# A change to a kernel

A Trainium2 kernel in Tile. Each change is traced through the code before it is run; then its result is given, and at the end why.

## The inputs

From the reference program:

~~~python
D_MODEL = 1024
BATCH = 1
SEQ = 1024
DEPTH = 1
DEC_BATCH = 1
DEC_SEQ = 32
PAST_LEN = 512
CHUNK = 64
N_HEADS = 16
HEAD_DIM = 64
ATTN_WIDTH = N_HEADS * HEAD_DIM
CONV_WIDTH = D_MODEL
CONV_K = 31
CONV_HIST = CONV_K - 1
Q_BLOCK = 128
EPS = 1e-6
OFF_Q = 0
OFF_K = OFF_Q + ATTN_WIDTH
OFF_V = OFF_K + ATTN_WIDTH
OFF_F = OFF_V + ATTN_WIDTH
OFF_GA = OFF_F + N_HEADS
OFF_UA = OFF_GA + ATTN_WIDTH
OFF_UB = OFF_UA + CONV_WIDTH
OFF_GB = OFF_UB + CONV_WIDTH
OFF_MA = OFF_GB + CONV_WIDTH
OFF_MB = OFF_MA + D_MODEL
IN_WIDTH = OFF_MB + D_MODEL
kernel_name = "fox_conformer_gated_hybrid_step"
_drawn_inputs = setup_inputs
def setup_inputs(seed: int = 0) -> dict:
    key = jax.random.key(seed)
    ks = jax.random.split(key, 20)
    nrm = lambda k, shape, scale: jax.random.normal(k, shape, jnp.float32) * scale
    return {
        "x_prompt": nrm(ks[0], (BATCH, SEQ, D_MODEL), 1.0),
        "x_sample": nrm(ks[1], (DEC_BATCH, DEC_SEQ, D_MODEL), 1.0),
        "cache_k": nrm(ks[2], (DEPTH, DEC_BATCH, PAST_LEN, N_HEADS, HEAD_DIM), 1.0),
        "cache_v": nrm(ks[3], (DEPTH, DEC_BATCH, PAST_LEN, N_HEADS, HEAD_DIM), 1.0),
        "cache_logf": jax.nn.log_sigmoid(nrm(ks[4], (DEPTH, DEC_BATCH, PAST_LEN, N_HEADS), 1.0) + 2.5),
        "state_conv": nrm(ks[5], (DEPTH, DEC_BATCH, CONV_HIST, CONV_WIDTH), 0.5),
        "norm_g": 1.0 + nrm(ks[6], (DEPTH, D_MODEL), 0.02),
        "w_in": nrm(ks[7], (DEPTH, D_MODEL, IN_WIDTH), D_MODEL ** -0.5),
        "b_f": jax.random.uniform(ks[8], (DEPTH, N_HEADS), jnp.float32, 1.0, 4.0),
        "q_g": 1.0 + nrm(ks[9], (DEPTH, HEAD_DIM), 0.02),
        "k_g": 1.0 + nrm(ks[10], (DEPTH, HEAD_DIM), 0.02),
        "w_dw": nrm(ks[11], (DEPTH, CONV_K, CONV_WIDTH), CONV_K ** -0.5),
        "b_dw": nrm(ks[12], (DEPTH, CONV_WIDTH), 0.02),
        "ln_g": 1.0 + nrm(ks[13], (DEPTH, CONV_WIDTH), 0.02),
        "ln_b": nrm(ks[14], (DEPTH, CONV_WIDTH), 0.02),
        "w_pa": nrm(ks[15], (DEPTH, ATTN_WIDTH, D_MODEL), ATTN_WIDTH ** -0.5),
        "w_pb": nrm(ks[16], (DEPTH, CONV_WIDTH, D_MODEL), CONV_WIDTH ** -0.5),
        "w_out": nrm(ks[17], (DEPTH, D_MODEL, D_MODEL), D_MODEL ** -0.5),
    }
def setup_inputs(seed=0):
    import zlib
    import numpy as np
    out = dict(_drawn_inputs(seed))
    spreads = {}
    factors = {'cache_logf': 6.42, 'q_g': 8.0, 'b_dw': 7.667, 'ln_g': 8.0, 'ln_b': 8.0}
    for name, (base, spread) in spreads.items():
        noise = np.random.default_rng([zlib.crc32(name.encode()), seed]).standard_normal(out[name].shape)
        drawn = base * np.exp(spread * noise) if base else spread * noise
        out[name] = __import__('jax').numpy.asarray(drawn.astype(out[name].dtype))
    for name, factor in factors.items():
        out[name] = (out[name] * factor).astype(out[name].dtype)
    return out
~~~

## The kernel

This version passes the check below. Parts that the changes do not touch are left out, as marked.

~~~python
from contextlib import ExitStack
import numpy as np
import concourse.bass as bass
import concourse.tile as tile
from concourse import mybir
F32 = mybir.dt.float32
F32R = mybir.dt.float32r
BF16 = mybir.dt.bfloat16
AF = mybir.ActivationFunctionType
ALU = mybir.AluOpType
AX = mybir.AxisListType
D = 1024
T = 1024
TS = 32
TT = T + TS
PAST = 512
H = 16
HD = 64
KT = 8
CH = 352
KC = 31
EPS = 1e-6
UW = 30 + T + 30 + TS
CW = T + 30 + TS
LNO = ((0,), (1, 2), (3,), (4, 5), (6,), (7,), ())
LNEXP = "natural_log_exp_and_others"
NFILL = 22
R_U, R_V, R_QK, R_G, R_A = 0.25, 0.17, 0.19, 0.27, 0.12
NWARM = 46
SAT = (2, 6, 10, 14)
SKEYS = PAST + TS
VC = 260
GROUPS = ("ua", "ub", "ga", "ma", "k", "q", "gb", "mb")
OUTW = ("pb", "pa", "out")
WIDX = {(g, f): i * 8 + f for i, g in enumerate(GROUPS + OUTW) for f in range(8)}
V_NG, V_BDW, V_LNG, V_LNB, V_QG, V_KG, V_WDW, V_BF = 0, 8, 16, 24, 32, 33, 34, 282
NV = 298
C_ID, C_CM, C_SM, C_BO, C_KM = 0, 128, 256, 288, 416
NCST = 544
WSP = ((0, 3), (3, 6), (6, 8))
XCH = ((0, 256), (256, 384), (640, 416))
def build(tc, xT, xt, wv, wf, ckT, cv, clT, stT, vec, cst, yT, kT, vO, lfO, cpT, csT):
    nc = tc.nc
    es = ExitStack()
    PS = bass.MemoryType.PSUM
    def pool(name, bufs=1, stack=es, **kw):
        return stack.enter_context(tc.tile_pool(name=name, bufs=bufs, reuse_waits="tile", **kw))
    dram = es.enter_context(tc.tile_pool(name="scr", bufs=1, space=bass.MemoryType.DRAM))
    s_q = dram.tile([2, D, T], F32, name="s_q")
    s_k = dram.tile([2, D, T], F32, name="s_k")
    s_v = dram.tile([8, 128, D], F32, name="s_v")
    s_vs = dram.tile([TS, D], F32, name="s_vs")
    s_aq = dram.tile([H, 8, T], F32, name="s_aq")
    s_ak = dram.tile([H, 8, T], F32, name="s_ak")
    s_cs = dram.tile([H, SKEYS], F32, name="s_cs")
    s_g = {g: dram.tile([8, 128, TT], F32, name=f"s_{g}") for g in ("ma", "mb", "ga", "gb")}
    s_ya = dram.tile([8, 128, TT], F32, name="s_ya")
    s_y = dram.tile([8, 128, TT], F32, name="s_y")
    s_o = dram.tile([8, 128, TT], F32, name="s_o")
    s_m = dram.tile([128, TT], F32, name="s_m")
# ... lines 61 to 63 left out
    mean = lnp.tile([128, TT], F32, name="mean")
    rstd = lnp.tile([128, TT], F32, name="rstd")
    rawp = [wp]
    def f32(ap):
        return ap.bitcast(F32)
    def load_raw(key, offset=2000):
        with tc.high_priority(offset=offset):
            rawp.append(rawp.pop(0))
            raw = rawp[-1].tile([128, KT, 128], F32, name="raw", tag="raw", bufs=1)
            nc.sync.dma_start(raw, wf[WIDX[key]])
        return raw
    def split_w(raw, offset=2000):
        with tc.high_priority(offset=offset):
            wh = wp.tile([128, KT, 128], F32R, name="wh", tag="wh")
            sides["wh"] = nc.scalar.copy(wh, raw)
            wl = wp.tile([128, KT, 128], F32R, name="wl", tag="wl")
            for k0, k1 in WSP:
                nc.gpsimd.tensor_sub(wl[:, k0:k1, :], raw[:, k0:k1, :], f32(wh[:, k0:k1, :]))
        return wh, wl
    def mms(ps, w, rh, rl, sl, kts=range(KT), first=True, last=True):
        wh, wl = w
        n, N = 0, 3 * len(kts)
        for kt in kts:
            for a, b in ((wh, rh), (wl, rh), (wh, rl)):
                nc.tensor.matmul(ps, a[:, kt, :], b(kt, sl), start=(first and n == 0), stop=(last and n == N - 1))
                n += 1
    def csl(c):
        return slice(c * CH, (c + 1) * CH)
    late = []
    chores = []
    sides = {}
    pace = {"tick": 0, "n": 0, "rate": 0.0, "credit": 0.0}
    def later(n, fn):
        pace["n"] += 1
        late.append((pace["tick"] + n, pace["n"], fn))
        late.sort(key=lambda e: e[:2])
    def beat():
# ... lines 101 to 105 left out
        while pace["credit"] >= 0 and (taps or chores):
            if chores:
                cost, fn = chores.pop(0)
                fn()
            else:
                cost = taps.pop(0)() or 1.0
            pace["credit"] -= cost
    plan = []
    split = {}
    def fetch():
        if plan:
            key = plan.pop(0)
            if not plan:
                rawp[:] = [wp]
            split[key] = split_v(key[1]) if key[0] == "v" else split_w(load_raw(key))
    def steps(key, rh, rl, pspool, evac):
        w = split.pop(key) if key in split else split_w(load_raw(key))
        for c in range(3):
            ps = pspool.tile([128, CH], F32, name="pj", tag="pj")
# ... lines 125 to 131 left out
            with tc.high_priority(offset=4000):
                evac(c, csl(c), ps)
            yield True
    def proj(*a):
        for _ in steps(*a):
            pass
    xp = pool("xp")
    xh = xp.tile([128, KT, TT], F32R, name="xh", tag="h")
    xl = xp.tile([128, KT, TT], F32R, name="xl", tag="l")
    X = lambda kt, sl: xh[:, kt, sl]
    XL = lambda kt, sl: xl[:, kt, sl]
    sg = pool("sg")
    def t352(name, bufs):
        return sg.tile([128, CH], F32, name=name, tag=name, bufs=bufs)
# ... lines 146 to 148 left out
    class Banks:
        n = 0
        def tile(self, *a, **k):
            self.n += 1
            return (pq if self.n % 5 == 4 else pjA).tile(*a, **k)
# ... lines 154 to 162 left out
    def pump(n):
        for _ in range(min(n, len(taps))):
            taps.pop(0)()
    PCS = ((0, T, 0), (T + 30, TS, T))
    def shift_of(y):
        shift = cvp.tile([128, TT], F32, name="shift", bufs=1)
        ones = cvp.tile([128, 128], F32R, name="ones", bufs=1)
        nc.gpsimd.memset(f32(ones), 1.0)
        yr = vp.tile([128, CW], F32R, name="yr", bufs=1)
        nc.scalar.copy(yr, y)
        later(5, lambda: shift_sums(ones, yr, shift))
    def shift_sums(ones, yr, shift):
        with tc.high_priority(offset=3000):
            for c in range(3):
                pm = st.tile([128, 512], F32, name="psh", tag="st")
                for a, b in pieces(c * CH, CH):
                    o = slice(b.start - 30, b.stop - 30)
                    nc.tensor.matmul(pm[:, a], ones, yr[:, o], start=True, stop=True)
                nc.scalar.mul(shift[:, csl(c)], pm[:, :CH], 1.0 / 128)
        nc.sync.dma_start(s_m, shift)
        sides["shift"] = shift
        taps[:0] = sums(0)
    def kept(f, y):
        nc.sync.dma_start(s_y[f, :, :T], y[:, :T])
        nc.sync.dma_start(s_y[f, :, T:], y[:, T + 30:])
    def from_shift(f, y):
        shift = sides["shift"]
        for o, n, a in PCS:
            nc.vector.tensor_sub(y[:, o:o + n], y[:, o:o + n], shift[:, a:a + n])
    def into_sums(f, y):
        for o, n, a in PCS:
            if f == 0:
                nc.vector.tensor_copy(mean[:, a:a + n], y[:, o:o + n])
            else:
                nc.vector.tensor_add(mean[:, a:a + n], mean[:, a:a + n], y[:, o:o + n])
        with tc.issue_after(sides["wh"].ins):
            nc.scalar.activation(y, y, AF.Square)
        eng = nc.vector if f == 6 else nc.gpsimd
        for o, n, a in PCS:
            if f == 0:
                eng.tensor_copy(rstd[:, a:a + n], y[:, o:o + n])
            else:
                eng.tensor_add(rstd[:, a:a + n], rstd[:, a:a + n], y[:, o:o + n])
        if f == 7:
            sides["ready"] = True
    def sums(f):
        return [lambda: from_shift(f, sides["y", f]), lambda: into_sums(f, sides["y", f])]
    def conv_taps(f):
        u = us.pop(f)
        def tap(i):
            w = vec_t[:, V_WDW + f * KC + i:V_WDW + f * KC + i + 1]
            if i == 0:
                y = sides["y", f] = cvt[0].tile([128, CW], F32, name="y", tag="y")
                nc.scalar.activation(y, u[:, 0:CW], AF.Identity, bias=vcol(V_BDW, f), scale=w)
                return 0.1
            y = sides["y", f]
            t = nc.vector.scalar_tensor_tensor(y, u[:, i:i + CW], w, y, op0=ALU.mult, op1=ALU.add)
            if f == 7:
                tc.keep_in_program_order(t)
            if i == KC - 1:
                kept(f, y)
        items = [lambda i=i: tap(i) for i in range(KC)]
        if f == 7:
            taps.extend(pend + items)
            pend.clear()
        else:
            taps.extend(items[:4] + pend + items[4:])
            pend[:] = sums(f) if f else []
    def pieces(o, n):
        if o + n <= T:
            return ((slice(0, n), slice(30 + o, 30 + o + n)),)
        return ((slice(0, T - o), slice(30 + o, 30 + T)), (slice(T - o, n), slice(60 + T, 60 + T + TS)))
    def u_tile(f):
        if f > 2:
            pump(len(taps) - 66)
        u = us[f] = cvt[0].tile([128, UW], F32, name="u", tag="u", bufs=3 if f < 7 else 1)
        nc.gpsimd.memset(u[:, 0:30], 0.0)
        nc.sync.dma_start(u[:, 30 + T:60 + T], stT[f])
        return u
    def u_done(f):
        u = us[f]
        nc.sync.dma_start(cpT[f], u[:, T:T + 30])
        nc.sync.dma_start(csT[f], u[:, 62 + T:62 + T + 30])
        conv_taps(f)
    def u_steps(f, pj):
        u = u_tile(f)
        def ev_ub(c, sl, ps):
            for a, b in pieces(c * CH, CH):
                nc.scalar.copy(u[:, b], ps[:, a])
            if c == 2:
                for b in (slice(30, 30 + T), slice(60 + T, 60 + T + TS)):
                    sides["sigmoid"] = nc.scalar.activation(u[:, b], u[:, b], AF.Sigmoid)
        def ev_ua(c, sl, ps):
            for a, b in pieces(c * CH, CH):
                nc.vector.tensor_mul(u[:, b], ps[:, a], u[:, b])
# ... lines 258 to 261 left out
    def u_proj(*a, **k):
        for _ in u_steps(*a, **k):
            pass
    xi = ExitStack()
    xip = pool("xip", 1, stack=xi, side="right")
    vec_t = cp.tile([128, NV], F32, name="vec_t")
    cst_t = xip.tile([128, NCST], F32, name="cst_t")
    xtok = {}
    def load_tok(t):
        r = min(128, TT - 128 * t)
        xtok[t] = xip.tile([128, D], F32, name="xtok", tag="xtok", bufs=9)
        if r < 128:
            nc.gpsimd.memset(xtok[t], 0.0)
        nc.sync.dma_start(xtok[t][:r], xt[128 * t:128 * t + r, :])
    order = ExitStack()
    E = mybir.EngineType
    order.enter_context(tc.manual_schedule(engines={E.PE, E.DVE, E.Activation}))
    raws = [xip.tile([128, KT, 128], F32, name="raw0", tag="raw0", bufs=2) for _ in range(2)]
    with tc.high_priority(offset=9000):
# ... lines 281 to 289 left out
        idle = xip.tile([128, CH], F32R, name="idle")
        nc.vector.memset(f32(idle), 0.0)
        warm = tr.tile([128, 512], F32, name="warm", tag="tr")
        for i in range(NWARM):
            nc.tensor.matmul(warm[:, :256], idle[:, :128], idle[:, :256], start=(i == 0), stop=(i == NWARM - 1))
    def vcol(base, f):
        return vec_t[:, base + f:base + f + 1]
    eps_t = cp.tile([128, 1], F32, name="eps_t")
    nc.vector.memset(eps_t, EPS)
    ident = cp.tile([128, 128], F32, name="ident")
    smask = cp.tile([128, TS], F32, name="smask")
    kmask = cp.tile([128, 128], F32, name="kmask")
    bones = cp.tile([128, 128], F32R, name="bones", tag="ob")
    qg8 = cp.tile([128, 1], F32, name="qg8")
    qs_t = cp.tile([128, 8, TS], F32, name="qs_t")
    ks_t = cp.tile([128, 8, TS], F32, name="ks_t")
    os_t = cp.tile([128, 8, TS], F32, name="os_t")
    rs9 = cp.tile([128, 9], F32, name="rs9")
    cq = cp.tile([128, 4], F32, name="cq")
    nc.vector.memset(rs9, 1.0)
    nc.scalar.preload_act_table_set(LNEXP)
    def newton(out, v, y):
        nc.vector.tensor_mul(out, y, y)
        nc.vector.scalar_tensor_tensor(out, out, -0.5, v, op0=ALU.mult, op1=ALU.mult)
        return nc.vector.scalar_tensor_tensor(out, out, 1.5, y, op0=ALU.add, op1=ALU.mult)
    half = slice(0, D // 2), slice(D // 2, D)
    rows = lambda t: min(128, TT - 128 * t)
    def squares(t, act=True, sl=slice(0, D), acc=None):
        r = rows(t)
        acc = rs9[:r, t:t + 1] if acc is None else acc
        sq = xip.tile([128, D], F32, name="sq", tag="sq", bufs=2)[:r, sl]
        x = xtok[t][:r, sl]
        if act:
            nc.scalar.activation(sq, x, AF.Square, accum_out=acc)
        else:
            nc.vector.scalar_tensor_tensor(sq, x, 1.0, x, op0=ALU.mult, op1=ALU.mult, accum_out=acc)
    def root(t0, nt):
        rs = rs9[:, t0:t0 + nt]
        v, y = [xip.tile([128, 4], F32, name=f"n4{i}", tag=f"n4{i}", bufs=2)[:, :nt] for i in range(2)]
        nc.vector.tensor_scalar(v, rs, 1.0 / D, EPS, op0=ALU.mult, op1=ALU.add)
        nc.scalar.activation(y, v, AF.Ln)
        nc.scalar.activation(y, y, AF.Exp, scale=-0.5)
        return lambda: newton(rs, v, y)
    def scale(t, h, pool=False):
        r = rows(t)
        x, f = xtok[t][:r, half[h]], rs9[:r, t:t + 1]
        if pool:
            nc.gpsimd.tensor_scalar(x, x, f, 1.0, op0=ALU.mult, op1=ALU.mult)
        else:
            nc.vector.tensor_scalar(x, x, f, None, op0=ALU.mult)
    behind = []
    def x_split(c, ws, u, jobs, ahead={}):
        o, n = XCH[c]
        sl = slice(o, o + n)
        pss = [pj.tile([128, 512], F32, name="pj", tag="pj") for _ in range(2)]
        def project(kt):
            for w, ps in zip(ws, pss):
                mms(ps[:, :n], w, X, XL, sl, range(kt, kt + 1), kt == 0, kt == KT - 1)
            if kt == KT - 1:
                for a, b in pieces(o, n):
                    nc.scalar.copy(u[:, b], pss[0][:, a])
                nc.vector.tensor_copy(ua0[:, sl], pss[1][:, :n])
                if c == 2:
                    for o2, n2, a2 in PCS:
                        b = slice(30 + o2, 30 + o2 + n2)
                        nc.scalar.activation(u[:, b], u[:, b], AF.Sigmoid)
                        nc.vector.tensor_mul(u[:, b], ua0[:, a2:a2 + n2], u[:, b])
        for kt in range(KT):
            pt = tr.tile([128, 512], F32, name="ptx", tag="tr") if kt % 3 == 2 else st.tile([128, 512], F32, name="ptx", tag="st")
            for j in range((n + 127) // 128):
                nc.tensor.transpose(pt[:, 128 * j:128 * j + 128],
                                    xtok[o // 128 + j][:, 128 * kt:128 * kt + 128], ident)
            nc.scalar.mul(xh[:, kt, sl], pt[:, :n], vcol(V_NG, kt))
# ... lines 363 to 374 left out
    ua0 = xip.tile([128, TT], F32, name="ua0")
    ws0 = [[xip.tile([128, KT, 128], F32R, name=a, tag=a, bufs=2) for a in ("wh0", "wl0")] for _ in range(2)]
    def high(i, p):
        ks = slice(*WSP[p])
        nc.scalar.copy(ws0[i][0][:, ks, :], raws[i][:, ks, :])
    def low(i, p, eng):
        ks = slice(*WSP[p])
        eng.tensor_sub(ws0[i][1][:, ks, :], raws[i][:, ks, :], f32(ws0[i][0][:, ks, :]))
    part = cp.tile([128, 1], F32, name="part")
    squares(0)
    squares(1, sl=half[0])
    squares(1, False, half[1], part)
    nc.vector.tensor_add(rs9[:, 1:2], rs9[:, 1:2], part)
    step = root(0, 2)
    high(0, 0)
    step()
    scale(0, 0)
    scale(1, 0, True)
    scale(1, 1, True)
    scale(0, 1)
    high(1, 0)
    low(0, 0, nc.vector)
    steps_of = {}
    def rooted(t0, nt):
        steps_of[t0] = root(t0, nt)
    def consts():
        nc.vector.tensor_copy(smask, cst_t[:, C_SM:C_SM + TS])
        nc.vector.tensor_copy(kmask, cst_t[:, C_KM:C_KM + 128])
        nc.vector.tensor_copy(bones, cst_t[:, C_BO:C_BO + 128])
        nc.vector.tensor_scalar(qg8, vec_t[:, V_QG:V_QG + 1], 0.125, None, op0=ALU.mult)
# ... lines 405 to 410 left out
    V, G = nc.vector, nc.gpsimd
    x_split(0, ws0, u0, {
        0: [lambda: low(1, 0, V), lambda: high(0, 1), lambda: low(0, 1, G)],
        1: [lambda: high(1, 1), lambda: low(1, 1, V), lambda: high(0, 2), lambda: low(0, 2, G)],
        2: [lambda: high(1, 2), lambda: low(1, 2, G), lambda: squares(2), lambda: squares(4, False)],
        3: [lambda: squares(3, sl=half[0]), lambda: squares(3, False, half[1], part),
            lambda: V.tensor_add(rs9[:, 3:4], rs9[:, 3:4], part)],
        4: [lambda: rooted(2, 3)],
        5: [lambda: scale(2, 0), lambda: scale(3, 0, True), lambda: scale(4, 0)],
        6: [lambda: scale(3, 1, True), lambda: scale(2, 1)],
        7: [lambda: scale(4, 1)]}, {5: lambda: steps_of[2]()})
    x_split(1, ws0, u0, {
        0: [lambda: squares(5), lambda: squares(6, False)],
        1: [lambda: squares(7)],
        2: [lambda: squares(8), lambda: rooted(5, 4)],
        4: [lambda: steps_of[5](), lambda: scale(5, 0), lambda: scale(6, 0, True)],
        5: [lambda: scale(7, 0), lambda: scale(8, 0), lambda: scale(6, 1, True)],
        6: [lambda: scale(5, 1), lambda: scale(7, 1)],
        7: [lambda: scale(8, 1)]})
# ... lines 430 to 441 left out
    z = zp.tile([128, 9, H], F32, name="z")
# ... lines 443 to 445 left out
    xsm = vp.tile([128, KT, TS], F32, name="xsm", bufs=1)
    nc.vector.tensor_add(xsm, f32(xh[:, :, T:]), f32(xl[:, :, T:]))
    def split_v(c):
        wh2, wl2, raws2 = [], [], []
        for hf in range(2):
            with tc.high_priority(offset=1500):
                raw = vp.tile([128, 4, VC], F32, name="vraw", tag="vraw", bufs=2)
                nc.sync.dma_start(raw, wv[c, :, hf * 4:hf * 4 + 4, :])
                wh = vp.tile([128, 4, VC], F32R, name="vwh", tag="vwh", bufs=4)
                nc.scalar.copy(wh, raw)
                wl = vp.tile([128, 4, VC], F32R, name="vwl", tag="vwl", bufs=4)
                for k in (0, 2):
                    nc.gpsimd.tensor_sub(wl[:, k:k + 2, :], raw[:, k:k + 2, :], f32(wh[:, k:k + 2, :]))
            wh2.append(wh)
            wl2.append(wl)
            raws2.append(raw)
        def running():
            ps = pj.tile([128, 512], F32, name="pjs", tag="pj")
            for n in range(2):
                for j in range(4):
                    nc.tensor.matmul(ps[32 * j:32 * j + 32, :VC], xsm[:, 2 * j + n, :],
                                     raws2[j // 2][:, (2 * j + n) % 4, :], start=(n == 0), stop=(n == 1))
            pace["credit"] -= 1.3
            later(4, lambda: gathered(ps))
        def gathered(ps):
            v4 = vp.tile([TS, 4, VC], F32, name="v4", tag="v4", bufs=1)
            for j in range(4):
                nc.scalar.copy(v4[:, j, :], ps[32 * j:32 * j + 32, :VC])
            vs = vp.tile([TS, VC], F32, name="vs", tag="vs", bufs=1)
            nc.vector.tensor_reduce(vs, v4.rearrange("p j n -> p n j"), axis=AX.X, op=ALU.add)
            nc.vector.tensor_copy(z[:TS, 8, 4 * c:4 * c + 4], vs[:, 256:])
            nc.sync.dma_start(vO[T:, 256 * c:256 * c + 256], vs[:, :256])
            nc.sync.dma_start(s_vs[:, 256 * c:256 * c + 256], vs[:, :256])
# ... lines 479 to 482 left out
    for c in range(4):
# ... lines 484 to 488 left out
            def shifted():
                shift_of(sides["y", 0])
# ... lines 491 to 493 left out
        for t in range(8):
            ps = pj.tile([128, 512], F32, name="pjv", tag="pj")
            n = 0
            for kt in range(KT):
                sl = slice(t * 128, t * 128 + 128)
                wh, wl = wh2[kt // 4][:, kt % 4, :], wl2[kt // 4][:, kt % 4, :]
                for a, b in ((xh[:, kt, sl], wh), (xl[:, kt, sl], wh), (xh[:, kt, sl], wl)):
                    nc.tensor.matmul(ps[:, :VC], a, b, start=(n == 0), stop=(n == 23))
                    n += 1
                beat()
            if t == 2:
                fetch()
            vf = vp.tile([128, 256], F32, name="vf", tag="vf", bufs=6)
            nc.scalar.copy(vf, ps[:, :256])
            nc.scalar.copy(z[:, t, 4 * c:4 * c + 4], ps[:, 256:260])
            nc.sync.dma_start(vO[t * 128:t * 128 + 128, 256 * c:256 * c + 256], vf)
            nc.sync.dma_start(s_v[t, :, 256 * c:256 * c + 256], vf)
    pvw.close()
    fp = pool("fp", 1, stack=pv, side="right")
    NZ = 9 * H
    zf = z.rearrange("p a b -> p (a b)")
    def small(name):
        return fp.tile([128, NZ], F32, name=name, tag=name)
    lf = fp.tile([128, 9, H], F32, name="lf")
    lfs = lf, lf.rearrange("p a b -> p (a b)")
    def log_sigmoid():
        lf, lff = lfs
        az, ee, s2, ac = small("az"), small("ee"), small("s2"), small("ac")
        V = nc.vector
# ... lines 523 to 541 left out
    def forget_sums():
        lfT = fp.tile([H, TT], F32, name="lfT")
        def turned(c):
            pt = tr.tile([128, 512], F32, name="ptr", tag="tr")
            for t in range(4 * c, min(4 * c + 4, 9)):
                r = 128 if t < 8 else TS
                nc.tensor.transpose(pt[:H, (t % 4) * 128:(t % 4) * 128 + r], lf[:r, t, :], ident[:r, :r])
            w = min(512, TT - c * 512)
            chores.append((0.4, lambda: nc.vector.tensor_copy(lfT[:, c * 512:c * 512 + w], pt[:H, :w])))
            if c == 2:
                forget_rows(lfT)
        for c in range(3):
            later(14 * c + 8, lambda c=c: turned(c))
    def forget_rows(lfT):
        on16 = fp.tile([H, T], F32R, name="on16")
        nc.gpsimd.memset(f32(on16), 1.0)
        ls = fp.tile([H, SKEYS], F32, name="ls")
        nc.sync.dma_start(ls[:, :PAST], clT)
        cc = fp.tile([H, T], F32, name="cc")
        csm = fp.tile([H, SKEYS], F32, name="csm")
        ch, cl, nch, ncl = [fp.tile([H, T], F32R, name=n) for n in ("ch", "cl", "nch", "ncl")]
        V = nc.vector
# ... lines 564 to 573 left out
        def out():
            nc.gpsimd.memset(cc, 0.0)
            for dst, rows in ((s_aq, (cc,) * 4 + (on16, on16, ch, cl)), (s_ak, (on16,) * 4 + (nch, ncl, on16, on16))):
                for i, rw in enumerate(rows):
                    nc.sync.dma_start(dst[:, i, :], rw if rw is cc else f32(rw))
            for h in range(H):
                nc.sync.dma_start(cq[32 * (h % 4):32 * (h % 4) + 32, h // 4:h // 4 + 1],
                                  s_cs[h, PAST:].rearrange("(n o) -> n o", o=1))
# ... lines 582 to 584 left out
    def qk(g, f):
        gv, dst, smp = (vec_t[:, V_KG:V_KG + 1], s_k, ks_t) if g == "k" else (qg8, s_q, qs_t)
        qn = tp.tile([128, TT], F32, name="qn", tag="qn")
        def ev(c, sl, ps):
            sqf = tp.tile([128, CH], F32, name="sqf", tag="sqf")
            sqh = tp.tile([128, CH], F32R, name="sqh", tag="sqh", bufs=3)
            sql = tp.tile([128, CH], F32R, name="sql", tag="sql", bufs=3)
            nc.scalar.activation(sqf, ps, AF.Square)
            nc.scalar.copy(sqh, sqf)
            def low():
                nc.vector.tensor_sub(sql, sqf, f32(sqh))
            later(2, low)
            later(11, lambda: root(c, sl, ps, sqh, sql))
        def root(c, sl, ps, sqh, sql):
            pm = st.tile([128, 512], F32, name="pst", tag="st")
            nc.tensor.matmul(pm[:, :CH], bones, sqh, start=True, stop=False)
            nc.tensor.matmul(pm[:, :CH], bones, sql, start=False, stop=True)
            ri = tp.tile([128, CH], F32, name="ri", tag="ri")
            nc.scalar.activation(ri, pm[:, :CH], AF.Ln, bias=eps_t, scale=1.0 / HD)
            nc.scalar.activation(ri, ri, AF.Exp, scale=-0.5)
            def scaled():
                nc.vector.scalar_tensor_tensor(qn[:, sl], ps, gv, ri, op0=ALU.mult, op1=ALU.mult)
                later(6, lambda: out(c))
            later(4, scaled)
        def out(c):
            n = CH if c < 2 else T - 2 * CH
            o = slice(c * CH, c * CH + n)
            qh = tp.tile([128, CH], F32R, name="qh", tag="qh")
            ql = tp.tile([128, CH], F32R, name="ql", tag="ql")
            nc.scalar.copy(qh[:, :n], qn[:, o])
            nc.gpsimd.tensor_sub(ql[:, :n], qn[:, o], f32(qh[:, :n]))
            nc.sync.dma_start(dst[0, f * 128:(f + 1) * 128, o], f32(qh[:, :n]))
            nc.sync.dma_start(dst[1, f * 128:(f + 1) * 128, o], f32(ql[:, :n]))
            if c == 2:
                if g == "k":
                    nc.sync.dma_start(kT[f], qn)
                nc.gpsimd.tensor_scalar(smp[:, f, :], qn[:, T:TT], 1.0, 1.0, op0=ALU.mult, op1=ALU.mult)
        proj((g, f), X, XL, pj, ev)
    def tables_again(last="sigmoid"):
        t = nc.scalar.preload_act_table_set(LNEXP)
        tc.add_manual_dep(t.ins, sides[last].ins.name,
                          mybir.DependencyInfo(mybir.DependencyClass.NoSync, mybir.DependencyReason.DATA),
                          reason="tables behind another's")
        sides["tables"] = t
# ... lines 629 to 641 left out
    def gate_steps(g, f, pj):
        def ev(c, sl, ps):
            t = t352("t", 3)
            if g == "ga":
                sides["silu"] = nc.scalar.activation(t, ps, AF.Silu)
            else:
                nc.scalar.copy(t, ps)
            nc.sync.dma_start(s_g[g][f, :, sl], t)
        return steps((g, f), X, XL, pj, ev)
    class Head:
        def __init__(self, h):
            self.h = h
        def load(self):
            h = self.h
            self.q = [hp.tile([n, T], F32R, name=a, tag=a) for a, n in (("QA", 72), ("QB", 128), ("KA", 72),
                                                                        ("KB", 128))]
            QA, QB, KA, KB = self.q
            hs = slice(64 * h, 64 * h + 64)
            nc.sync.dma_start(f32(QA[0:64]), s_q[0, hs, :])
            nc.sync.dma_start(f32(QA[64:72]), s_aq[h])
# ... lines 662 to 667 left out
            if h % 2 == 0:
                self.V = heads[h + 1].V = hp.tile([128, 8, 128], F32, name="V", tag="V")
# ... lines 670 to 701 left out
    def filler():
        for n in range(NFILL):
            yield from gate_steps(*fills.pop(0), opening if n < 2 else pq)
    class Opening:
        n = 0
        def tile(self, shape, dt, **k):
            self.n += 1
            if self.n == 2:
                return psT.tile([128, 512], dt, name="pj", tag="T")[:, :CH]
            if self.n == 4:
                return psS.tile([128, 1, 512], dt, name="pj", tag="S1")[:, 0, :CH]
            return pq.tile(shape, dt, **k)
    opening = Opening()
    flow = filler()
    def fill(n):
        for _ in range(n):
            next(flow, None)
    class Sample:
        def __init__(self, g):
            self.g = g
        def load(self):
            g = self.g
            self.kc = kc = ap.tile([128, 2, PAST], F32, name="kc", tag="kc", bufs=1)
            nc.sync.dma_start(kc, ckT[2 * g:2 * g + 2].rearrange("a p n -> p a n"))
            self.vc = vc = ap.tile([128, 4, 256], F32, name="vc", tag="ot")
            nc.sync.dma_start(vc, cv[:, :, 256 * g:256 * g + 256])
            self.pf = pf = ap.tile([128, SKEYS], F32, name="pf", tag="pf", bufs=1)
            for j in range(4):
                nc.sync.dma_start(pf[32 * j:32 * j + 32, :], s_cs[4 * g + j:4 * g + j + 1, :].broadcast_to([32, SKEYS]))
        def scores(self):
            g, kc, pf = self.g, self.kc, self.pf
            ps = [psT.tile([128, 512], F32, name="psR", tag="T") for _ in range(2)]
            for j in range(4):
                rows = slice(64 * (j % 2), 64 * (j % 2) + 64)
                q = qs_t[rows, 2 * g + j // 2, :]
                nc.tensor.matmul(ps[0][32 * j:32 * j + 32, :], q, kc[rows, j // 2, :], start=True, stop=True)
                nc.tensor.matmul(ps[1][32 * j:32 * j + 32, :TS], q, ks_t[rows, 2 * g + j // 2, :],
                                 start=True, stop=True)
            nc.vector.scalar_tensor_tensor(pf[:, :PAST], ps[0], cq[:, g:g + 1], pf[:, :PAST],
                                           op0=ALU.add, op1=ALU.subtract)
            nc.vector.scalar_tensor_tensor(pf[:, PAST:], ps[1][:, :TS], cq[:, g:g + 1], pf[:, PAST:],
                                           op0=ALU.add, op1=ALU.subtract)
            nc.vector.tensor_add(pf[:, PAST:], pf[:, PAST:], smask)
            nm = ap.tile([128, 3], F32, name="nm", tag="nm", bufs=6)
            nc.vector.tensor_reduce(nm[:, 0:1], pf, axis=AX.X, op=ALU.max, negate=True)
            nc.scalar.activation(pf, pf, AF.Exp, bias=nm[:, 0:1], accum_out=nm[:, 1:2])
            nc.vector.reciprocal(nm[:, 2:3], nm[:, 1:2])
            nc.vector.tensor_scalar(pf, pf, nm[:, 2:3], None, op0=ALU.mult)
        def turn(self):
            pf = self.pf
            self.pts = pts = ap.tile([128, 7, 128], F32, name="pts", tag="kc", bufs=1)
            g = self.g
            self.vn = pts[:TS, 5:7, :].rearrange("p a n -> p (a n)")
            nc.sync.dma_start(pts[:TS, 5:7, :], s_vs[:, 256 * g:256 * g + 256].rearrange("p (a n) -> p a n", a=2))
            pt = psT.tile([128, 512], F32, name="ptr2", tag="T")
            for b in range(4):
                nc.tensor.transpose(pt[:, 128 * b:128 * b + 128], pf[:, 128 * b:128 * b + 128], ident)
            nc.scalar.copy(pts[:, 0:4, :], pt.rearrange("p (b q) -> p b q", b=4))
            pt = psT.tile([128, 512], F32, name="ptr2", tag="T")
            nc.tensor.transpose(pt[:TS, :128], pf[:, PAST:], ident)
            nc.scalar.copy(pts[:TS, 4, :], pt[:TS, :128])
        def values(self):
            vc, vn, pts, g = self.vc, self.vn, self.pts, self.g
            po = psT.tile([128, 512], F32, name="po", tag="T")
            for p in range(2):
                for b in range(5):
                    for j in (2 * p, 2 * p + 1):
                        o = po[64 * (j % 2):64 * (j % 2) + 64, 32 * p:32 * p + 32]
                        js, qs = slice(64 * j, 64 * j + 64), slice(32 * j, 32 * j + 32)
                        v, t = (vc[:, b, js], pts[:, b, qs]) if b < 4 else (vn[:, js], pts[:TS, 4, qs])
                        nc.tensor.matmul(o, v, t, start=(b == 0), stop=(b == 4))
            nc.vector.tensor_copy(os_t[:, 2 * g:2 * g + 2, :], po[:, :64].rearrange("p (a n) -> p a n", a=2))
    class Attend:
        def __init__(self, head):
            self.head, self.acc, self.nm = head, {}, {}
        def most(self, i):
            QA, _, KA, _ = self.head.q
            nk = (i + 1) * 128
            nb = 1 if nk <= 512 else 2
            ps = psS.tile([128, nb, 512], F32, name="psS", tag="S" if nb == 2 else "S1")
            w = nk // nb
            for b in range(nb):
                nc.tensor.matmul(ps[:, b, :w], QA[:, i * 128:i * 128 + 128], KA[:, b * w:b * w + w],
                                 start=True, stop=True)
            r = i % 4
            if r == 0:
                self.nm[i // 4] = ap.tile([128, 4], F32, name="nm4", tag="nm4", bufs=4)
            nm = self.nm[i // 4]
            nc.vector.tensor_tensor_reduce(ps[:, :nb, :w], ps[:, :nb, :w],
                                           wmask[:, T - nk:].rearrange("p (b n) -> p b n", b=nb), -1.0, 1e30,
                                           op0=ALU.add, op1=ALU.min, accum_out=nm[:, r:r + 1])
        def least(self, c):
            pt = psT.tile([128, 512], F32, name="pm", tag="T")
            nc.tensor.transpose(pt[:4, :128], self.nm[c], ident)
            nc.vector.tensor_mul(self.head.q[0][64:68, 512 * c:512 * c + 512].rearrange("p (b n) -> p b n", b=4),
                                 pt[:4, :128].unsqueeze(1).broadcast_to([4, 4, 128]),
                                 ident[:4, :4].unsqueeze(2).broadcast_to([4, 4, 128]))
        def weights(self, c, j):
            QA, QB, KA, KB = self.head.q
            ps = psT.tile([128, 512], F32, name="psT", tag="T")
            q0 = max(0, 128 * (j - 4 * c))
            ks, qs = slice(128 * j, 128 * j + 128), slice(512 * c + q0, 512 * c + 512)
            nc.tensor.matmul(ps[:, q0:], KB[:, ks], QB[:, qs], start=True, stop=False)
            nc.tensor.matmul(ps[:, q0:], KA[:, ks], QA[:, qs], start=False, stop=True)
            if j >= 4 * c:
                diag = ps[:, q0:q0 + 128]
                nc.vector.tensor_add(diag, diag, kmask)
            p = PT[c]
            with tc.issue_after(sides["tables"].ins):
                sides['weights'] = nc.scalar.activation(p[:, j, q0:], ps[:, q0:], AF.Exp)
            if j == 1:
                self.acc[c] = ap.tile([128, 512], F32, name="acc", tag=f"acc{c}{self.head.h % 2}", bufs=1)
                nc.gpsimd.tensor_add(self.acc[c], p[:, 0, :], p[:, 1, :])
            elif j:
                a = self.acc[c]
                nc.gpsimd.tensor_add(a[:, q0:], a[:, q0:], p[:, j, q0:])
        def values(self, c):
            e = self.head.h % 2
            V, ot, p = self.head.V, self.head.ot, PT[c]
            hd = slice(64 * e, 64 * e + 64)
            njb = 4 * c + 4
            po = psT.tile([128, 512], F32, name="po", tag="T")
            for j in range(0, njb, 2):
                q0 = 256 if j == njb - 2 else 0
                for o in range(2):
                    nc.tensor.matmul(po[64 * o:64 * o + 64, q0:], V[:, j + o, hd], p[:, j + o, q0:],
                                     start=(j == 0), stop=(j == njb - 2), skip_group_check=True)
            osl = slice(c * 512, c * 512 + 512)
            own = slice(64 * e, 64 * e + 64)
            oth = slice(64 - 64 * e, 128 - 64 * e)
            nc.scalar.copy(ot[own, osl], po[oth, :])
            nc.vector.tensor_add(ot[own, osl], ot[own, osl], po[own, :])
        def sums(self, other):
            four = [(c, e, a.acc[c]) for c in range(2) for e, a in enumerate((other, self))]
            pl = psT.tile([128, 512], F32, name="pl", tag="T")
            for i, (c, e, acc) in enumerate(four):
                nc.tensor.matmul(pl[32 * i:32 * i + 32, :], ones_f[:, 0:32], acc, start=True, stop=True)
            ln = self.acc[0]
            nc.scalar.activation(ln, pl, AF.Ln)
            self.g = ap.tile([128, T], F32, name="ga", tag="kc", bufs=1)
            nc.sync.dma_start(self.g, s_g["ga"][self.head.h // 2, :, :T])
            ot = self.head.ot
            rs = self.acc[1], ap.tile([128, 512], F32, name="rs", tag="rs", bufs=1)
            yield
            for i, (c, e, acc) in enumerate(four):
                for u in range(2):
                    q = 64 * e + 32 * u
                    with tc.issue_after(sides["weights"].ins):
                        nc.scalar.activation(rs[c][q:q + 32, :], ln[32 * i:32 * i + 32, :], AF.Exp, scale=-1.0)
                if e:
                    nc.gpsimd.tensor_mul(rs[c], rs[c], self.g[:, c * 512:c * 512 + 512])
                yield
            for c in range(2):
                osl = slice(c * 512, c * 512 + 512)
                nc.vector.tensor_mul(ot[:, osl], ot[:, osl], rs[c])
                if c == 0:
                    yield
            nc.sync.dma_start(s_o[self.head.h // 2, :, :T], ot)
    PT = [ap.tile([128, 4 * n, 512], F32, name=f"pt{n}", bufs=1) for n in (1, 2)]
    for n, pt_ in enumerate(PT):
        for j in range(4 * n, 4 * n + 4, 2):
            nc.gpsimd.memset(pt_[:, j + 1, 128 * (j % 4):128 * (j % 4) + 128], 0.0)
    att = [Attend(h) for h in heads]
    cmask = ap.tile([128, 128], F32, name="cmask", tag="kc", bufs=1)
    nc.sync.dma_start(cmask, cst[:, C_CM:C_CM + 128])
    wmask = ap.tile([128, T], mybir.dt.bfloat16, name="wmask", bufs=1)
    nc.gpsimd.memset(wmask[:, :T - 128], 0.0)
    nc.gpsimd.tensor_copy(wmask[:, T - 128:], cmask)
    sample = {4 * h + 4: Sample(g) for g, h in enumerate(SAT)}
    def over_channels(acc, put):
        for c in range(3):
            pm = psT.tile([128, 512], F32, name="psn", tag="T")
            nc.tensor.matmul(pm[:, :CH], ones_f, acc[:, csl(c)], start=True, stop=True)
            put(csl(c), pm[:, :CH])
            yield
    def layernorm():
        shift = sides["shift"]
        for _ in range(4):
            yield
        yield from over_channels(mean, lambda sl, ps: nc.scalar.mul(mean[:, sl], ps, 1.0 / D))
        def put(sl, ps):
            t = t352("t", 3)
            nc.scalar.activation(t, mean[:, sl], AF.Square)
            nc.vector.scalar_tensor_tensor(rstd[:, sl], ps, 1.0 / D, t, op0=ALU.mult, op1=ALU.subtract)
            nc.vector.tensor_add(mean[:, sl], mean[:, sl], shift[:, sl])
            nc.vector.tensor_scalar(rstd[:, sl], rstd[:, sl], EPS, None, op0=ALU.add)
        yield from over_channels(rstd, put)
        for c in range(6):
            sl = slice(c * CH // 2, c * CH // 2 + CH // 2)
            v, y = rstd[:, sl], t352("t", 3)[:, :CH // 2]
            nc.scalar.activation(y, v, AF.Ln)
            nc.scalar.activation(y, y, AF.Exp, scale=-0.5)
            yield
            w = t352("t", 3)[:, :CH // 2]
            nc.vector.tensor_copy(w, v)
            newton(v, w, y)
            yield
    ones_f = cp.tile([128, 128], F32, name="ones_f", tag="ob")
    nc.vector.memset(ones_f, 1.0)
    ln = layernorm()
    sides["shift"] = ap.tile([128, TT], F32, name="shift", bufs=1)
    nc.sync.dma_start(sides["shift"], s_m)
    heads[1].load()
    def most(h, *js):
        if h < H:
            for j in js:
                att[h].most(j)
    for j in range(4):
        most(0, 4 + j, j)
        fill(8 if j == 3 else 4)
    att[0].least(0)
    att[0].least(1)
    fill(8)
    norm = iter(())
    for h in range(H):
        a = att[h]
        b = att[h + 1] if h + 1 < H else None
        if h % 2 == 0:
            a.head.ot = b.head.ot = ap.tile([128, T], F32, name="ot", tag="ot", bufs=2)
        for s in range(4):
            k = 4 * h + s
            if k + 3 in sample:
                sample[k + 3].load()
            if s == 0:
                if h:
                    last = att[h - 1]
                    last.values(0)
                    last.values(1)
                    if h % 2 == 0:
                        norm = last.sums(att[h - 2])
                        next(norm)
                    a.least(1)
                fill(4)
                for j in range(4):
                    a.weights(0, j)
                next(norm, None)
                fill(4)
                next(norm, None)
            elif s == 1:
                if k - 1 in sample:
                    sample[k - 1].scores()
                a.weights(1, 0)
                most(h + 1, 0)
                fill(2)
                a.weights(1, 1)
                most(h + 1, 1)
                most(h + 1, 4)
                next(norm, None)
                fill(2)
                a.weights(1, 2)
                a.weights(1, 3)
                most(h + 1, 2)
                next(norm, None)
                fill(4)
                next(norm, None)
            elif s == 2:
                most(h + 1, 3)
                most(h + 1, 5)
                next(norm, None)
                fill(2)
                if k - 2 in sample:
                    sample[k - 2].turn()
# ... lines 964 to 970 left out
                fill(2)
            else:
                if k - 3 in sample:
                    sample[k - 3].values()
# ... lines 975 to 995 left out
    ah = pap.tile([128, KT, TT], F32R, name="ah", tag="h")
    al = pap.tile([128, KT, TT], F32R, name="al", tag="l")
    class Banks3:
        n = 0
        def tile(self, *a, **k):
            self.n += 1
            return (pq if self.n % 8 == 0 else pj3).tile(*a, **k)
# ... lines 1003 to 1006 left out
    def big(name):
        return bg.tile([128, TT], F32, name=name, tag="big")
    gs = sg2.tile([128, 8, TS], F32, name="gs", bufs=1)
    nc.sync.dma_start(gs, s_g["ga"][:, :, T:].rearrange("f p n -> p f n"))
    nc.vector.tensor_mul(os_t, os_t, gs)
    def a_half(f):
        a = big("a3")
        nc.sync.dma_start(a[:, :T], s_o[f, :, :T])
        nc.vector.tensor_copy(a[:, T:], os_t[:, f, :])
        nc.scalar.copy(ah[:, f, :], a)
        nc.vector.tensor_sub(al[:, f, :], a, f32(ah[:, f, :]))
    chl = []
    def ln_out(f):
# ... lines 1020 to 1027 left out
        if not chl:
            chl.append(xp.tile([128, KT, TT], F32R, name="c_h", tag="h"))
            chl.append(xp.tile([128, KT, TT], F32R, name="c_l", tag="l"))
        nc.scalar.copy(chl[0][:, f, :], y)
        nc.gpsimd.tensor_sub(chl[1][:, f, :], y, f32(chl[0][:, f, :]))
    def last_gate():
        for _ in gate_steps(*fills.pop(0), pj3):
            pass
# ... lines 1036 to 1040 left out
    def ln_step(f):
        for g in LNO[f - 1]:
            ln_out(g)
    def outproj(g, rh, rl, mk, between=lambda f: None):
# ... lines 1045 to 1047 left out
        pss = [pjC.tile([128, CH], F32, name="pj", tag="pj") for _ in range(3)]
# ... lines 1049 to 1060 left out
    def mk_pa(f):
        sma = [sg2.tile([128, CH], F32, name="sma", tag="sma") for _ in range(3)]
        for c in range(3):
            nc.sync.dma_start(sma[c], s_g["ma"][f, :, csl(c)])
            with tc.issue_after(sides["wh"].ins):
                nc.scalar.activation(sma[c], sma[c], AF.Tanh, scale=0.5)
        def ev(c, sl, ps):
            nc.vector.scalar_tensor_tensor(sma[c], sma[c], 1.0, ps, op0=ALU.add, op1=ALU.mult)
            nc.sync.dma_start(s_ya[f, :, sl], sma[c])
        return ev
    outproj("pa", lambda kt, sl: ah[:, kt, sl], lambda kt, sl: al[:, kt, sl], mk_pa, ln_step)
    ch_, cl_ = chl
    mh = pap.tile([128, KT, TT], F32R, name="mh", tag="h")
    ml = pap.tile([128, KT, TT], F32R, name="ml", tag="l")
    def mk_pb(f):
        smb = big("smb")
        nc.sync.dma_start(smb, s_g["mb"][f])
        nc.scalar.activation(smb, smb, AF.Tanh, scale=0.5)
        ya = big("ya")
        nc.sync.dma_start(ya, s_ya[f])
        def ev(c, sl, ps):
            nc.vector.scalar_tensor_tensor(smb[:, sl], smb[:, sl], 1.0, ps, op0=ALU.add, op1=ALU.mult)
            nc.vector.tensor_add(smb[:, sl], smb[:, sl], ya[:, sl])
            nc.scalar.copy(mh[:, f, sl], smb[:, sl])
            nc.gpsimd.tensor_sub(ml[:, f, sl], smb[:, sl], f32(mh[:, f, sl]))
        return ev
    outproj("pb", lambda kt, sl: ch_[:, kt, sl], lambda kt, sl: cl_[:, kt, sl], mk_pb)
    def mk_out(f):
        xres = big("xres")
        nc.sync.dma_start(xres, xT[:, f, :])
        def ev(c, sl, ps):
            nc.vector.scalar_tensor_tensor(xres[:, sl], ps, 0.5, xres[:, sl], op0=ALU.mult, op1=ALU.add)
            nc.sync.dma_start(yT[f, :, sl], xres[:, sl])
        return ev
# ... lines 1095 to 1097 left out
_SHAPES = {
# ... lines 1099 to 1101 left out
def layouts(x_prompt, x_sample, cache_k, cache_v, cache_logf, state_conv, norm_g, w_in, b_f, q_g, k_g,
# ... lines 1103 to 1108 left out
    W = a["w_in"][0]
    off = {"q": 0, "k": D, "v": 2 * D, "f": 3 * D, "ga": 3 * D + H, "ua": 4 * D + H, "ub": 5 * D + H,
           "gb": 6 * D + H, "ma": 7 * D + H, "mb": 8 * D + H}
    def tiles(w):
        return w.reshape(8, 128, 8, 128).transpose(2, 1, 0, 3)
# ... lines 1114 to 1122 left out
    def cols(v):
        return v.reshape(8, 128).T
    vec = c(np.concatenate([
        cols(a["norm_g"][0]), cols(a["b_dw"][0]), cols(a["ln_g"][0]), cols(a["ln_b"][0]),
        np.tile(a["q_g"][0], 2)[:, None], np.tile(a["k_g"][0], 2)[:, None],
# ... lines 1128 to 1140 left out
def unlayout(o):
    def tok(a):
        return np.asarray(a).reshape(D, TT).T
# ... lines 1144 to 1148 left out
    C = np.ascontiguousarray
# ... lines 1150 to 1154 left out
def kernel(**inputs):
    import concourse.bacc as _bacc
    from concourse.bass_utils import run_bass_kernel_spmd as _run
    nc = _bacc.Bacc("TRN2", target_bir_lowering=False, num_devices=1)
    ins = layouts(**inputs)
    aps = {k: nc.dram_tensor(k, a.shape, F32, kind="ExternalInput").ap() for k, a in ins.items()}
    for k, s in _SHAPES.items():
        aps[k] = nc.dram_tensor(k, s, F32, kind="ExternalOutput").ap()
    with tile.TileContext(nc, schedule_with_timeline_sim=True) as tc:
        build(tc, **aps)
    r = _run(nc, [ins], core_ids=[0])
    return unlayout(r.results[0])
~~~

## The check

Each version is built for the chip and then run in the instruction-level simulator with its race detector on. The run must end, and the outputs must be finite and agree with the reference within bounds. A version can fail by a data race, a semaphore race, a deadlock, NaN or inf, wrong values, a read of memory that it has not written, or a refusal by the build. The simulator fills memory that was never written with NaN and refuses most reads of bytes that still belong to an earlier tile. Tile gives a tile its slot at its first write; tiles of one tag take their slots in the order in which the code first writes them, while other ready work may be reordered; a deadlock over slots is found when the kernel is built.

## Change 1, to the kernel above

~~~diff
--- before.py
+++ after.py
@@ -819,18 +819,19 @@
             e = self.head.h % 2
             V, ot, p = self.head.V, self.head.ot, PT[c]
             hd = slice(64 * e, 64 * e + 64)
-            njb = 4 * c + 4
+            d = 4 * c
             po = psT.tile([128, 512], F32, name="po", tag="T")
-            for j in range(0, njb, 2):
-                q0 = 256 if j == njb - 2 else 0
-                for o in range(2):
-                    nc.tensor.matmul(po[64 * o:64 * o + 64, q0:], V[:, j + o, hd], p[:, j + o, q0:],
-                                     start=(j == 0), stop=(j == njb - 2), skip_group_check=True)
-            osl = slice(c * 512, c * 512 + 512)
             own = slice(64 * e, 64 * e + 64)
             oth = slice(64 - 64 * e, 128 - 64 * e)
-            nc.scalar.copy(ot[own, osl], po[oth, :])
-            nc.vector.tensor_add(ot[own, osl], ot[own, osl], po[own, :])
+            turns = [(j, own if j % 2 else oth, 0) for j in range(d)]
+            turns += [(d, oth, 0), (d + 1, own, 128), (d + 2, own, 256), (d + 3, oth, 384)]
+            for j, half, q0 in turns:
+                nc.tensor.matmul(po[half, q0:], V[:, j, hd], p[:, j, q0:],
+                                 start=(j < 2), stop=(j in (d + 2, d + 3)), skip_group_check=True)
+            q0 = 0 if c else 128
+            o = c * 512
+            nc.scalar.copy(ot[own, o:o + 512], po[oth, :])
+            nc.vector.tensor_add(ot[own, o + q0:o + 512], ot[own, o + q0:o + 512], po[own, q0:])
         def sums(self, other):
             four = [(c, e, a.acc[c]) for c in range(2) for e, a in enumerate((other, self))]
             pl = psT.tile([128, 512], F32, name="pl", tag="T")
@@ -858,9 +859,7 @@
                     yield
             nc.sync.dma_start(s_o[self.head.h // 2, :, :T], ot)
     PT = [ap.tile([128, 4 * n, 512], F32, name=f"pt{n}", bufs=1) for n in (1, 2)]
-    for n, pt_ in enumerate(PT):
-        for j in range(4 * n, 4 * n + 4, 2):
-            nc.gpsimd.memset(pt_[:, j + 1, 128 * (j % 4):128 * (j % 4) + 128], 0.0)
+    nc.gpsimd.memset(PT[0][:, 1, :128], 0.0)
     att = [Attend(h) for h in heads]
     cmask = ap.tile([128, 128], F32, name="cmask", tag="kc", bufs=1)
     nc.sync.dma_start(cmask, cst[:, C_CM:C_CM + 128])
~~~

### Trace

**Step 1, the hunks.**
- Hunk 1a: `njb` becomes `d = 4 * c`. The pair loop becomes a list `turns` of (block, partition half, first column). `own` and `oth` move above it. Touched: the `po` bank of tag "T", V, and PT[c].
- Hunk 1b: `start` becomes `j < 2`, and `stop` becomes `j in (d + 2, d + 3)`.
- Hunk 1c: the evacuation keeps the full-width ScalarE copy of `po[oth, :]`. The VectorE add takes columns from `q0`, 128 for c = 0 and 0 for c = 1.
- Hunk 2: four memsets over PT[0] and PT[1] become one, on `PT[0][:, 1, :128]`.

**Step 2, names.** `own` and `oth` are assigned before the comprehension that reads them, and both sit in a method body, so they resolve. `half` is also an outer tuple, but the loop target makes it local to `values`, which never uses the tuple. The integer `o` replaces both the old loop variable and `osl`. No use of `osl` or `njb` is left in this method.

**Step 3, c = 0 by hand.** d = 0, so the comprehension is empty and `turns` is (0, oth, 0), (1, own, 128), (2, own, 256), (3, oth, 384).
- Half oth gets block 0 on columns 0:512 with start, then block 3 on 384:512 with stop.
- Half own gets block 1 on 128:512 with start, then block 2 on 256:512 with stop.

By causality, query columns 0:128 need block 0 only, 128:256 need 0 and 1, 256:384 need 0 to 2, and 384:512 need 0 to 3. Adding the halves gives exactly that.

**Step 4, c = 1 by hand.** d = 4. First come (0, oth, 0), (1, own, 0), (2, oth, 0), (3, own, 0). The rest are (4, oth, 0), (5, own, 128), (6, own, 256), (7, oth, 384). Own collects 1, 3, 5, 6 and oth collects 0, 2, 4, 7. All eight blocks appear once. The first in each half, j = 0 and j = 1, carries start. The last in each, j = 6 = d + 2 and j = 7 = d + 3, carries stop. No block is lost or doubled.

**Step 5, does one start clear the other half's bits?** Both halves share one 2 KiB bank. The PSUM page of the Trainium skill says that a start clears the bits of the whole bank, but only on the 32-partition quadrants that the output touches. The halves are partitions 0:64 and 64:128, two quadrants each, with none in common. For c = 0, block 1's start at column 128 clears own's quadrants across the bank and sets the bits of 128:512. Block 2 on 256:512 finds them set and adds. Block 3 likewise lands on bits that block 0 set over 0:512. For c = 1, the narrower later writes lie inside the full-width start of each half. The accumulation is sound.

**Step 6, stop on a narrower range.** For c = 0 own's columns 128:256 are last written without stop. Can their read go wrong? The read waits for the last matmul through the dependency on `po`.

**Step 7, is unwritten PSUM read?** Own's columns 0:128 are not written when c = 0, and hold whatever the bank had. The copy reads `po[oth, :]`, fully covered by block 0. The add reads `po[own, q0:]` with `q0 = 0 if c else 128`, hence 128:512, fully covered by block 1. For c = 1 it reads 0:512, covered by block 1's full-width start. Both reads stay inside written columns.

**Step 8, is `ot` complete?** The copy writes `ot[own, o:o + 512]` in full: 0:512 or 512:1024. The add then covers 128:512 or 512:1024, with both SBUF slices and the PSUM slice 384 or 512 wide. `ot` columns 0:128 keep block 0's product, which is their whole sum. The add reads what the copy wrote, so Tile orders VectorE behind ScalarE. That also keeps the two engines from reading the bank together. The add has one PSUM input, as VectorE requires.

**Step 9, which bytes of PT do the matmuls read without the memsets?** `weights` has `q0 = max(0, 128 * (j - 4 * c))` and writes `p[:, j, q0:]`. That gives first column 0 for j ≤ d, then 128, 256 and 384 for d+1, d+2 and d+3. The matmuls read `p[:, j, q0:]` with the same starts: block 5 from 128, 6 from 256, 7 from 384. For PT[0]: 1 from 128, 2 from 256, 3 from 384. Every column read has been written.

**Step 10, the other reader of PT.** At j == 1, GpSimd runs `tensor_add(self.acc[c], p[:, 0, :], p[:, 1, :])` at full width. For c = 1, block 1 is written from column 0. For c = 0, block 1 is written from 128, so columns 0:128 come from the memset. The retained `PT[0][:, 1, :128]` is exactly that region, and no `weights` call ever overwrites it, so its zeros survive all sixteen heads. Later adds use `a[:, q0:]` and `p[:, j, q0:]` alike, reaching no removed region. This was the most likely place for a NaN, and the retained line closes it.

**Step 11, PT[1]'s first write moves.** It was a GpSimd memset and is now the ScalarE Exp of `a.weights(1, 0)` at h = 0, s = 1. The tile has its own name and tag with one buffer, so no same-tag tile is ahead of it. Any wait for the bytes' earlier owner falls on that activation. Could it close a cycle? The printed readers of PT[1] all follow that write in program order, and nothing before it consumes PT[1]. Lines 964 to 970 and 975 to 995 are left out and not judged.

**Step 12, reuse across heads.** `last.values(0)` and `last.values(1)` precede the next head's `a.weights(0, j)` in the code. The matmul reads of PT are thus tracked before the overwriting Exps. The narrower reads lie wholly inside each block's written range, so the ordering covers them.

**Step 13, operand legality.** `V[:, j, hd]` is 128 by 64, the moving operand is 128 partitions by 128 to 512 columns, and the output starts at partition 0 or 64 within one bank. Both operands stay F32. Two consecutive matmuls into own (d+1, d+2) are safe, since the TensorE page states that MATMULs complete in program order. Regrouping the sum only changes fp32 rounding.

**Step 14, weighing.** No fault was found. The riskiest new access is the c = 0 read of a half whose first 128 columns are never written; `po[own, q0:]` with q0 = 128 closes it. Next is the full-width accumulator add, closed by the one memset kept. The forecast is that the version passes.

Verdict before the run: it passes the check (chance of passing: 93 in 100).

### Result

The version passed the check. It also gave the right result on a Trainium2 chip.

## Why change 1 passed

A near version read memory that it had not written, or went out of bounds:

~~~text
RuntimeError: Attempt to read data for sbuf tensor pt1_6451 (id: 606) accessed memory that's potentially conflicting with
  - u_4598 (line 238, 
~~~

From that version to this one:

~~~diff
--- before.py
+++ after.py
@@ -860,4 +860,5 @@
             nc.sync.dma_start(s_o[self.head.h // 2, :, :T], ot)
     PT = [ap.tile([128, 4 * n, 512], F32, name=f"pt{n}", bufs=1) for n in (1, 2)]
+    nc.gpsimd.memset(PT[0][:, 1, :128], 0.0)
     att = [Attend(h) for h in heads]
     cmask = ap.tile([128, 128], F32, name="cmask", tag="kc", bufs=1)
~~~

The change could most easily break at a second reader of `PT[0]`. The matmuls now read `p[:, j, q0:]` from the same first columns that `weights` writes (0, 128, 256, 384), so they need no zeros. The accumulator, however, still starts with `nc.gpsimd.tensor_add(self.acc[c], p[:, 0, :], p[:, 1, :])` at full width. For c = 0, block 1 is written only from column 128, so columns 0:128 depend on the kept `nc.gpsimd.memset(PT[0][:, 1, :128], 0.0)`. For c = 1, block 1 is full width.

The near version lacks exactly that line. Its message names `pt1`, which is `PT[0]` by `name=f"pt{n}"`, and a conflict with an earlier `u` tile. The reading instruction is not shown; likely it is this add, the only printed reader of those columns.

The deciding rule is that, for most reads, every byte read must first be written under its own tile. It comes from the check and the message.

In PSUM, own's columns 0:128 stay unwritten for c = 0, and `po[own, q0:]` with `q0 = 0 if c else 128` skips them. Each half's start clears bits only in its own quadrants, as the PSUM page of the Trainium skill states.

The trace in hindsight. Step 10 decided the case: it found the full-width add and tied columns 0:128 of block 1 to the one memset kept, which is the line the near version lacks. Steps 5, 7 and 9 close the PSUM bits, the unwritten PSUM columns and the matmul reads, and their recounted ranges agree with the code. Step 11 stopped at left-out lines on the moved first write of `PT[1]`; the build and the passing check settle that no slot deadlock arises there. The right result on the chip supports step 5's account of two groups in separate quadrants of one bank.

To carry over. When zero-filling memsets are cut because one reader was narrowed, list every other reader of the same tile and compare its first column, block by block, with the first column written. Here the full-width accumulator add still needed one filled region.
